# First expert block: row selection split into two column halves over two PSUM banks, with the transposes, row copies, lookups and semaphore counts rearranged around it

A Trainium2 kernel in raw Bass, reviewed for correctness before it was run.

## The reference

~~~python
import math
import jax, jax.numpy as jnp
from jax import lax
import numpy as np
D_MODEL = 1024
BATCH = 1
SEQ = 512
DEPTH = 1
HEAD_DIM = 64
HEADS_PER_GROUP = 4
DILATION_GROUPS = ((128, 1), (512, 4), (2048, 16))
N_GROUPS = len(DILATION_GROUPS)
N_ATTN_HEADS = N_GROUPS * HEADS_PER_GROUP
ATTN_WIDTH = N_ATTN_HEADS * HEAD_DIM
ATTN_OUT_WIDTH = HEADS_PER_GROUP * HEAD_DIM
QUERY_BLOCK = 128
CONV_WIDTH = D_MODEL // 2
CONV_KERNEL = 31
N_BRANCHES = 2
SPLIT_POINTS = (ATTN_WIDTH, 2 * ATTN_WIDTH, 3 * ATTN_WIDTH, 3 * ATTN_WIDTH + 2 * CONV_WIDTH)
IN_COLS = 3 * ATTN_WIDTH + 2 * CONV_WIDTH + N_BRANCHES * D_MODEL
N_BUCKETS = 32
MAX_DISTANCE = 2048
N_EXPERTS = 16
N_EXPERT_GROUPS = 4
EXPERTS_PER_GROUP = N_EXPERTS // N_EXPERT_GROUPS
TOP_K = 2
D_FF_EXPERT = D_MODEL
MOE_BLOCK = 128
ALPHA = (2 * DEPTH) ** 0.25
BETA = (8 * DEPTH) ** -0.25
LN_EPS = 1e-5
kernel_name = "hybrid_dilated_attn_conformer_grouped_moe_deepnorm"
def layer_norm(x, g, b):
    xf = x.astype(jnp.float32)
    mu = xf.mean(-1, keepdims=True)
    var = jnp.square(xf - mu).mean(-1, keepdims=True)
    y = (xf - mu) * lax.rsqrt(var + LN_EPS) * g.astype(jnp.float32) + b.astype(jnp.float32)
    return y.astype(x.dtype)
def t5_bucket(dist):
    max_exact = N_BUCKETS // 2
    n = jnp.maximum(dist, 0)
    nf = jnp.maximum(n, 1).astype(jnp.float32)
    large = max_exact + (jnp.log(nf / max_exact) / math.log(MAX_DISTANCE / max_exact)
                         * (N_BUCKETS - max_exact)).astype(jnp.int32)
    large = jnp.minimum(large, N_BUCKETS - 1)
    return jnp.where(n < max_exact, n, large)
def dilated_group_attention(q, k, v, rel_bias, window, dilation):
    B, S, H, dh = q.shape
    r = dilation
    L = S // r
    W = window // r
    bq = math.gcd(L, QUERY_BLOCK)
    nb = L // bq
    bk = bq + W
    qb = q.reshape(B, nb, bq, r, H, dh)
    pad = ((0, 0), (W, 0), (0, 0), (0, 0), (0, 0))
    kp = jnp.pad(k.reshape(B, L, r, H, dh), pad)
    vp = jnp.pad(v.reshape(B, L, r, H, dh), pad)
    kidx = jnp.arange(nb)[:, None] * bq + jnp.arange(bk)[None, :]
    kb = kp[:, kidx]
    vb = vp[:, kidx]
    qi = jnp.arange(bq)[:, None]
    kj = jnp.arange(bk)[None, :]
    dist = qi + W - kj
    key_pos = (jnp.arange(nb) * bq)[:, None, None] + kj[None] - W
    valid = (dist >= 0) & (dist <= W) & (key_pos >= 0)
    bias = jnp.moveaxis(rel_bias[t5_bucket(dist * r)], -1, 0)
    s = jnp.einsum('bnqchd,bnkchd->bnchqk', qb, kb).astype(jnp.float32) * (dh ** -0.5)
    s = s + bias.astype(jnp.float32)
    s = jnp.where(valid[None, :, None, None], s, -jnp.inf)
    m = s.max(-1, keepdims=True)
    p = jnp.exp(s - m)
    den = p.sum(-1)
    o = jnp.einsum('bnchqk,bnkchd->bnqchd', p / den[..., None], vb.astype(jnp.float32))
    o = o.reshape(B, S, H, dh)
    lse = m[..., 0] + jnp.log(den)
    lse = jnp.transpose(lse, (0, 1, 4, 2, 3)).reshape(B, S, H)
    return o, lse
def conformer_conv(u, conv_w, conv_b, ln_g, ln_b, w_out):
    a, gate = jnp.split(u, 2, axis=-1)
    h = a * jax.nn.sigmoid(gate)
    h = lax.conv_general_dilated(h, conv_w[:, None, :], window_strides=(1,),
                                 padding=[(CONV_KERNEL - 1, 0)],
                                 dimension_numbers=('NWC', 'WIO', 'NWC'),
                                 feature_group_count=CONV_WIDTH) + conv_b
    h = jax.nn.silu(layer_norm(h, ln_g, ln_b))
    return h @ w_out
def gated_mixer(x, w_in, rel_bias, conv_w, conv_b, conv_ln_g, conv_ln_b, w_attn_out, w_conv_out, w_o):
    B, S, _ = x.shape
    proj = x @ w_in
    q, k, v, u, g = jnp.split(proj, list(SPLIT_POINTS), axis=-1)
    q = q.reshape(B, S, N_ATTN_HEADS, HEAD_DIM)
    k = k.reshape(B, S, N_ATTN_HEADS, HEAD_DIM)
    v = v.reshape(B, S, N_ATTN_HEADS, HEAD_DIM)
    outs, lses = [], []
    for gi, (window, dilation) in enumerate(DILATION_GROUPS):
        hs = slice(gi * HEADS_PER_GROUP, (gi + 1) * HEADS_PER_GROUP)
        o, lse = dilated_group_attention(q[:, :, hs], k[:, :, hs], v[:, :, hs],
                                         rel_bias[:, hs], window, dilation)
        outs.append(o)
        lses.append(lse)
    mix_w = jax.nn.softmax(jnp.stack(lses), axis=0)
    attn = jnp.einsum('gbsh,gbshd->bshd', mix_w, jnp.stack(outs))
    attn = attn.reshape(B, S, ATTN_OUT_WIDTH).astype(x.dtype)
    attn_branch = attn @ w_attn_out
    conv_branch = conformer_conv(u, conv_w, conv_b, conv_ln_g, conv_ln_b, w_conv_out)
    gates = jax.nn.sigmoid(g.astype(jnp.float32)).astype(x.dtype).reshape(B, S, N_BRANCHES, D_MODEL)
    merged = gates[:, :, 0] * attn_branch + gates[:, :, 1] * conv_branch
    return merged @ w_o
def grouped_moe(x2d, router_w, w_gu, w_dn):
    N, D = x2d.shape
    probs = jax.nn.softmax((x2d @ router_w).astype(jnp.float32), axis=-1)
    grp = probs.reshape(N, N_EXPERT_GROUPS, EXPERTS_PER_GROUP)
    group_score = lax.top_k(grp, TOP_K)[0].sum(-1)
    g_sel = jnp.argmax(group_score, axis=-1)
    in_group = jnp.take_along_axis(grp, g_sel[:, None, None], axis=1)[:, 0]
    top_vals, top_local = lax.top_k(in_group, TOP_K)
    expert_idx = g_sel[:, None] * EXPERTS_PER_GROUP + top_local
    gate_w = top_vals / top_vals.sum(-1, keepdims=True)
    n_slots = N * TOP_K
    e_flat = expert_idx.reshape(-1).astype(jnp.int32)
    tok = jnp.arange(n_slots) // TOP_K
    counts = jnp.zeros((N_EXPERTS,), jnp.int32).at[e_flat].add(1)
    padded = (counts + MOE_BLOCK - 1) // MOE_BLOCK * MOE_BLOCK
    pad_end = jnp.cumsum(padded)
    pad_start = pad_end - padded
    cnt_start = jnp.cumsum(counts) - counts
    order = jnp.argsort(e_flat, stable=True)
    sorted_e = e_flat[order]
    rank = jnp.arange(n_slots) - cnt_start[sorted_e]
    dest = jnp.zeros((n_slots,), jnp.int32).at[order].set((pad_start[sorted_e] + rank).astype(jnp.int32))
    n_blocks = -(-(n_slots + N_EXPERTS * (MOE_BLOCK - 1)) // MOE_BLOCK)
    buf = jnp.zeros((n_blocks * MOE_BLOCK, D), x2d.dtype).at[dest].set(x2d[tok])
    block_e = jnp.minimum(jnp.searchsorted(pad_end, jnp.arange(n_blocks) * MOE_BLOCK, side='right'),
                          N_EXPERTS - 1)
    def expert_block(args):
        xb, e = args
        a, b = jnp.split(xb @ w_gu[e], 2, axis=-1)
        return (jax.nn.silu(a) * b) @ w_dn[e]
    y_buf = lax.map(expert_block, (buf.reshape(n_blocks, MOE_BLOCK, D), block_e)).reshape(-1, D)
    y_slots = y_buf[dest].reshape(N, TOP_K, D)
    return jnp.einsum('nk,nkd->nd', gate_w.astype(x2d.dtype), y_slots)
def setup_inputs(seed: int = 0) -> dict:
    key = jax.random.key(seed)
    ks = jax.random.split(key, 18)
    f32 = jnp.float32
    def nrm(k, shape, fan_in, scale=1.0):
        return jax.random.normal(k, shape, f32) * (scale * fan_in ** -0.5)
    def gain(k, shape):
        return 1.0 + 0.02 * jax.random.normal(k, shape, f32)
    def small(k, shape):
        return 0.02 * jax.random.normal(k, shape, f32)
    x = jax.random.normal(ks[0], (BATCH, SEQ, D_MODEL), f32)
    w_in = nrm(ks[1], (DEPTH, D_MODEL, IN_COLS), D_MODEL)
    w_in = w_in.at[..., 2 * ATTN_WIDTH:3 * ATTN_WIDTH].multiply(BETA)
    return {
        "x": x,
        "w_in": w_in,
        "w_attn_out": nrm(ks[2], (DEPTH, ATTN_OUT_WIDTH, D_MODEL), ATTN_OUT_WIDTH),
        "w_conv_out": nrm(ks[3], (DEPTH, CONV_WIDTH, D_MODEL), CONV_WIDTH),
        "w_o": nrm(ks[4], (DEPTH, D_MODEL, D_MODEL), D_MODEL, BETA),
        "conv_w": nrm(ks[5], (DEPTH, CONV_KERNEL, CONV_WIDTH), CONV_KERNEL),
        "conv_b": small(ks[6], (DEPTH, CONV_WIDTH)),
        "conv_ln_g": gain(ks[7], (DEPTH, CONV_WIDTH)),
        "conv_ln_b": small(ks[8], (DEPTH, CONV_WIDTH)),
        "ln_mix_g": gain(ks[9], (DEPTH, D_MODEL)),
        "ln_mix_b": small(ks[10], (DEPTH, D_MODEL)),
        "expert_w_gate_up": nrm(ks[11], (DEPTH, N_EXPERTS, D_MODEL, 2 * D_FF_EXPERT), D_MODEL, BETA),
        "expert_w_down": nrm(ks[12], (DEPTH, N_EXPERTS, D_FF_EXPERT, D_MODEL), D_FF_EXPERT, BETA),
        "ln_ffn_g": gain(ks[13], (DEPTH, D_MODEL)),
        "ln_ffn_b": small(ks[14], (DEPTH, D_MODEL)),
        "router_w": nrm(ks[15], (D_MODEL, N_EXPERTS), D_MODEL),
        "rel_bias": 0.5 * jax.random.normal(ks[16], (N_BUCKETS, N_ATTN_HEADS), f32),
    }
def reference(x, w_in, w_attn_out, w_conv_out, w_o, conv_w, conv_b, conv_ln_g, conv_ln_b,
              ln_mix_g, ln_mix_b, expert_w_gate_up, expert_w_down, ln_ffn_g, ln_ffn_b,
              router_w, rel_bias):
    B, S, D = x.shape
    for l in range(DEPTH):
        h = gated_mixer(x, w_in[l], rel_bias, conv_w[l], conv_b[l], conv_ln_g[l], conv_ln_b[l],
                        w_attn_out[l], w_conv_out[l], w_o[l])
        x = layer_norm(ALPHA * x + h, ln_mix_g[l], ln_mix_b[l])
        m = grouped_moe(x.reshape(B * S, D), router_w, expert_w_gate_up[l], expert_w_down[l])
        x = layer_norm(ALPHA * x + m.reshape(B, S, D), ln_ffn_g[l], ln_ffn_b[l])
    return x
_drawn_inputs = setup_inputs
def setup_inputs(seed=0):
    import zlib
    import numpy as np
    out = dict(_drawn_inputs(seed))
    spreads = {}
    factors = {'conv_b': 6.404,
     'conv_ln_g': 25.363,
     'conv_ln_b': 64.631,
     'ln_ffn_g': 20.876,
     'ln_ffn_b': 21.752,
     'rel_bias': 20.761,
     'ln_mix_b': 2.702,
     'w_attn_out': 3.86}
    for name, (base, spread) in spreads.items():
        noise = np.random.default_rng([zlib.crc32(name.encode()), seed]).standard_normal(out[name].shape)
        drawn = base * np.exp(spread * noise) if base else spread * noise
        out[name] = __import__('jax').numpy.asarray(drawn.astype(out[name].dtype))
    for name, factor in factors.items():
        out[name] = (out[name] * factor).astype(out[name].dtype)
    return out
~~~

## The kernel before

This version passed the check below.

Parts that the change does not touch are left out, as marked.

~~~python
from contextlib import ExitStack
import math
import numpy as np
import concourse.bass as bass
from concourse import mybir
F32 = mybir.dt.float32
F32R = mybir.dt.float32r
I32 = mybir.dt.int32
ALU = mybir.AluOpType
ACT = mybir.ActivationFunctionType
AX = mybir.AxisListType
P = 128
D = 1024
S = 512
NT = S // P
KT = D // P
HD = 64
NG = 3
DIL = (1, 4, 16)
HPG = 4
GW = HPG * HD
AW = NG * GW
CW = D // 2
CT = CW // P
TAPS = 31
NBUCKET = 32
MAXDIST = 2048
NE = 16
EG = 4
FF = D
ALPHA = 2.0 ** 0.25
EPS = 1e-5
NEG = -1.0e30
GTW = 384
CH = 2048
CC = CH // KT
RM, HM = 3, 2
RE = 16
AHEAD = 4
LATER = 2
EARLY = (5, 7, 26, 27, 28, 29)
GU, DN = 8, 4
TAB = 32
MAXOV = TAB - 1 - NE
HALF = P // 2
STRIP = 32
STACK = 32 + HPG
PIECES = ((0, 1), (1, 2), (2, 3), (3, 4), (4, 6), (6, 8))
SHARE = (2, 3, 1, 2, 1, 6, 1, 4, 1, 3, 3, 3, 3, 3, 2, 2)
WIDE, HALVED = 5, 7
ROUTER_OPS = 15
BY_PLACE = (0, 1, WIDE, HALVED, 9, 10, 11, 12, 13, 3, 14, 15, 2, 4, 6, 8)
FIXED = NE - 1
SECOND = TAB - 1
SKIP = 8 * S
STEPS = [(i, half) for i in range(FIXED) for half in ((None,) if SHARE[i] <= 3 else (0, 1))]
EXTRA = len(STEPS) - FIXED
def strips_of(i):
    return SHARE[i] if isinstance(i, int) else SHARE[FIXED]
def slots_of(i):
    return STRIP * strips_of(i)
def ring_slot(p):
    return None if p in EARLY else (p - sum(q < p for q in EARLY)) % RE
# ... lines 64 to 72 left out
def gate_bank(j):
    return 0 if isinstance(j, int) and j == 0 else 3
def gates(half):
    return GU if half is None else GU // 2
def downs(half):
    return DN if half is None else DN // 2
def chunk_places():
    gate, down, at = [], [], 0
    for j, (i, half) in enumerate(STEPS):
        gate.append(at)
        at += gates(half)
        if j == 2:
            at += LATER
        if j > 0:
            down.append(at)
            at += downs(STEPS[j - 1][1]) - (LATER if j == 1 else 0)
    return gate, down, at
GATE_AT, DOWN_AT, STATIC = chunk_places()
LATER_AT = GATE_AT[2] + GU
SPLIT = {GATE_AT[j] + c for j, (_, half) in enumerate(STEPS) if half is not None for c in range(gates(half))}
LATE = STATIC - 12 * FIXED
LATE_SLOTS = [ring_slot(STATIC - RE + k) for k in range(12)]
REST_SLOTS = [ring_slot(STATIC - DN + k) for k in range(DN)]
PRESUM = 2
LATE_BANK = 5
def mixer_chunks():
    q0, k0, v0, u0, g0 = 0, AW, 2 * AW, 3 * AW, 3 * AW + 2 * CW
    out = []
    for half in range(2):
        out += [("in", u0 + half * CC), ("in", u0 + CW + half * CC)]
    out += [("in", q0), ("in", k0), ("in", v0)]
    out += [("in", q0 + GW), ("in", k0 + GW), ("vpair", 0), ("vpair", 1)]
    out += [("in", q0 + 2 * GW), ("in", k0 + 2 * GW)]
    out += [("in", g0 + D + c * CC) for c in range(4)]
    out += [("in", g0 + c * CC) for c in range(4)]
    out += [("conv", 0), ("conv", 1), ("attn", 0)]
    out += [("o", c) for c in range(4)]
    return out
CHUNKS = mixer_chunks()
NM = len(CHUNKS)
U_STEPS = range(0, 8)
QKV_STEPS = range(8, 26)
PAIR_STEPS = range(18, 22)
PAIR = 9
G1_STEPS = range(26, 34)
G0_STEPS = range(34, 42)
CONV_STEPS = range(42, 50)
ATTN_STEPS = range(50, 58)
UNITS = NG * NT
UNIT_STEP = [14 + u if u < 4 else 20 + u - 4 if u < 8 else 26 + u - 8 for u in range(UNITS)]
STEP_UNIT = {s: u for u, s in enumerate(UNIT_STEP)}
# ... lines 124 to 148 left out
CONV_PLAN = conv_plan()
STEP_END = [s for s in range(58) if chunk_of_step(s)[2]]
def tokens(row, g, i):
    return row[..., i * P:(i + 1) * P] if g == 0 else row[..., i::4]
def build(nc, x, w_attn_out, w_conv_out, w_o, ln_mix_g, ln_mix_b, expert_w_gate_up, expert_w_down,
# ... lines 154 to 156 left out
    with ctx:
        base = (nc.sbuf_base + 63) // 64 * 64
        KB = 1024
        def at(name, shape, dt, kb):
            return nc.alloc_sbuf_tensor_at(name, shape, dt, offset=base + int(kb * KB)).ap()
        def sem(name):
            return ctx.enter_context(nc.semaphore(name))
# ... lines 164 to 191 left out
        RAW_KB = (184.5, 160, 168.5, 176.5, 152, 40, 48, 32, 0, 16, 56, 72, 64, 80, 8, 24)
# ... lines 193 to 293 left out
        ps = ctx.enter_context(nc.psum_tensor("ps", [P, 8, S], F32)).ap()
        x1n = nc.dram_tensor("x1n", [S, D], F32).ap()
        yd = nc.dram_tensor("yd", [2 * S, D], F32).ap()
        slotd = nc.dram_tensor("slotd", [P * TAB, 3], I32).ap()
        raw_in_m = [sem(f"raw_in_m{s}") for s in range(RM)]
        SHARED = {5: 1, 6: 2, 7: 0}
        raw_in = [raw_in_m[SHARED[s]] if s in SHARED else sem(f"raw_in{s}") for s in range(RE)]
        M_USES = [len(range(SHARED[s] or RM, NM, RM)) if s in SHARED else 0 for s in range(RE)]
# ... lines 302 to 369 left out
        def in_tiles(tile, n):
            kind, _ = CHUNKS[n]
            k = {"in": KT, "vpair": 4, "conv": CT, "attn": 2, "o": 2}[kind]
            return tile.rearrange("p (k c) -> p k c", k=k)
        def rows_of(i):
            n = slots_of(i)
            flat = xt_strip[i % 2] if isinstance(i, int) else xt_strip[1]
# ... lines 377 to 384 left out
        SUM_BANK = (6, 4, 0, 2)
# ... lines 386 to 390 left out
        def _(sp):
# ... lines 392 to 419 left out
            for n in range(1, NM):
                if n > RM:
                    sp.wait_ge(lo_ready, n - RM + 1)
                if n == 2:
                    sp.dma_start(ident, c_square[0]).then_inc(sq_in, 16)
                if n == 12:
                    fetch_ring(0)
# ... lines 427 to 504 left out
        def _(pool):
# ... lines 506 to 521 left out
            pool.wait_ge(m_ready, KT)
            pool.dma_start(x1, x_v).then_inc(xr_in, 16)
            pool.memset(xe[1], 0.0).then_inc(pool_set, 1)
            for t in range(NT):
# ... lines 526 to 530 left out
                pool.wait_ge(ln1_scaled, t + 1)
                pool.dma_start(x1n_v[t], x1[:, t]).then_inc(x1n_out, 16)
            def fetch_rows(dst, index, table, done):
                pool.indirect_dma_start(dst, None, table, bass.IndirectOffsetOnAxis(index, 0),
# ... lines 535 to 546 left out
            def scatter(i):
# ... lines 548 to 552 left out
                elif i == 0:
                    pool.wait_ge(chunk_used, LATER_AT + LATER)
                    for row, v in enumerate((ln_mix_g, ln_mix_b, ln_ffn_g, ln_ffn_b)):
                        pool.dma_start(norm_rows[row * STRIP:row * STRIP + 1], v).then_inc(ln_in, 16)
            pool.wait_ge(pool_set, 3)
            pool.wait_ge(yd_clear, 16 * 2 * NT)
# ... lines 559 to 600 left out
        def _(pe):
# ... lines 602 to 656 left out
            def weighted_values(u):
# ... lines 658 to 671 left out
                mm.then_inc(att_o, 1)
            def values_half(i, part):
                n = PAIR + part
                h_, l_ = in_tiles(hi_m[n % HM], n), in_tiles(lo_m[n % HM], n)
# ... lines 676 to 812 left out
            def logit_strips(t):
                pe.wait_ge(x1T_sb, t + 1)
                for k in range(KT):
                    if t == NT - 1 and k == KT // 2:
                        pe.wait_ge(x1T_sb, t + 2)
                    at_ = slice(k % 4 * STRIP, k % 4 * STRIP + NE)
                    mm = pe.matmul(ps[at_, 2 * t, 0:P], rwg[:, k], x1T[t % 2][:, k * P:(k + 1) * P],
                                   start=(k < 4), stop=(k >= 4))
# ... lines 821 to 826 left out
            for place, (c, t) in enumerate(order):
# ... lines 828 to 843 left out
                for half in range(2):
                    if c == 0:
                        pe.wait_ge(mga, 2 * t + half + 1)
                    col = slice(half * 512, (half + 1) * 512)
                    for k in range(2):
                        kk = 2 * c + k
                        with_hi(ps[:, 2 * t + half], xh[:, kk, tok], h_[:, k, col], xl[:, kk, tok], h_[:, k, col], kk == 0)
                    if opens and half == 0:
                        pe.wait_ge(lo_ready, n + 1)
                    for k in range(2):
                        kk = 2 * c + k
                        mm = with_lo(ps[:, 2 * t + half], xh[:, kk, tok], l_[:, k, col], kk == KT - 1)
                    if (c, t, half) == (3, NT - 1, 0):
                        mm.then_inc(wo_done, 1)
                if c == 3:
                    mm.then_inc(wo_done, 1)
                elif t == NT - 1:
                    mm.then_inc(wo_used, 1)
            def keep_running(times):
                for _ in range(times):
                    pe.matmul(ps[:, 0, 0:P], ident, ones, start=True, stop=True)
            logit_strips(2)
            transpose_z(3)
            router_logits(1)
            router_logits(2)
            keep_running(2)
            logit_strips(3)
            keep_running(1)
            router_logits(3)
            keep_running(13)
            pe.wait_ge(sel_ready, 1)
            pe.matmul(ps[:, 1, 0:(NT + 1) * NE], upper, sel_cnt.rearrange("p t e -> p (t e)"), start=True, stop=False,
                      skip_group_check=True)
            for t in range(NT):
                rest = NT - t
                mm = pe.matmul(ps[:, 1, (t + 1) * NE:(NT + 1) * NE].rearrange("p (t e) -> p t e", e=NE), ones,
                               sel[:, t].unsqueeze(1).to_broadcast([P, rest, NE]), start=False, stop=(rest == 1),
                               skip_group_check=True)
            mm.then_inc(rank_mm, 1)
            keep_running(2)
            n0 = slots_of(0)
            def pick_rows():
                pe.wait_ge(ln1_scaled, NT)
                for t in range(NT):
                    pe.wait_ge(sel_blk, t + 1)
                    for half in range(2):
                        for g in range(n0 // STRIP):
                            q = 2 * half + g
                            mm = pe.matmul(ps[q * STRIP:(q + 1) * STRIP, 6], pe_sel[:, 0, t, g * STRIP:(g + 1) * STRIP],
                                           x1[:, t, half * 512:(half + 1) * 512], start=(t == 0), stop=(t == NT - 1))
                mm.then_inc(row_T, 1)
            def turn_rows(b):
                pe.wait_ge(row_sb, (1, 2, 3, 5)[b])
                pe.transpose(ps[:, 5 + b // 2 * 2, b * P:(b + 1) * P], pick[:, b * P:(b + 1) * P], ident).then_inc(row_T, 1)
            def lookup(t):
                mm = pe.matmul(ps[:, 4, 0:2], pe_sel[:, 1, t], vt[:, t], start=(t == 0), stop=(t == NT - 1))
                if t == NT - 1:
                    mm.then_inc(idx_mm, 1)
            def transpose_rows(i, done):
                n = min(slots_of(i), P)
                if not (isinstance(done, int) and done == 0):
                    pe.wait_ge(hT_ready, done)
                if isinstance(i, int):
                    pe.wait_ge(xe_in[i % 2], (i + 1) // 2 * 16)
                else:
                    pe.wait_ge(xe_late, (i - FIXED + 1) * 16)
                    pe.sem_inc(steps_begun, 1)
                src = xe[i % 2] if isinstance(i, int) else xe[1]
                for k in range(KT):
                    mm = pe.transpose(ps[:, 6 + k // 4, k % 4 * n:(k % 4 + 1) * n], src[0:n, k * P:(k + 1) * P],
                                      ident[0:n, 0:n])
                if isinstance(i, int) and i == WIDE:
                    pe.wait_ge(lnf_sb, 1)
                    pe.wait_ge(second, 16)
                    for k in range(KT):
                        mm = pe.transpose(ps[:, 5, k * HALF:(k + 1) * HALF], xe2[:, k * P:(k + 1) * P],
                                          ident[0:HALF, 0:HALF])
                mm.then_inc(xe_T, 1)
            def gate_chunk(i, c, w, xt, bank):
                cols = [part[:, q * 512:(q + 1) * 512] for part in w for q in range(4 // len(w))]
                cols = [cols[0], cols[2], cols[1], cols[3]]
                for g in range(strips_of(i)):
                    for s in range(4):
                        at_ = slice(s * STRIP, (s + 1) * STRIP)
                        mm = pe.matmul(ps[at_, bank + g], xt[:, c, g * STRIP:(g + 1) * STRIP],
                                       cols[s], start=(c == 0), stop=(c == GU - 1))
                mm.then_inc(chunk_used, 1)
            def half_gate_chunk(i, c, w, xt, bank):
                for k in (2 * c, 2 * c + 1):
                    for g in range(strips_of(i)):
                        for s in range(4):
                            at_ = slice(s * STRIP, (s + 1) * STRIP)
                            col = k % 2 * D + s * 256
                            mm = pe.matmul(ps[at_, bank + g // 2, g % 2 * 256:(g % 2 + 1) * 256],
                                           xt[:, k, g * STRIP:(g + 1) * STRIP], w[:, col:col + 256],
                                           start=(k == 0 and g % 2 == 0), stop=(k == KT - 1), skip_group_check=True)
                mm.then_inc(chunk_used, 1)
            def down_chunk(i, c, w, h):
                for g in range(strips_of(i)):
                    for k in range(2):
                        for o in range(2):
                            at_ = slice((2 * k + o) * STRIP, (2 * k + o + 1) * STRIP)
                            kk = 2 * c + k
                            mm = pe.matmul(ps[at_, g], h[:, g, kk % 4, kk // 4],
# ... lines 948 to 950 left out
            def last_down_chunk(c, w, h):
                for k in (2 * c, 2 * c + 1):
                    for o in range(2):
                        for g in range(SHARE[FIXED]):
                            at_ = slice((2 * o + g) * STRIP, (2 * o + g + 1) * STRIP)
                            col = k % 2 * D + o * 512
                            mm = pe.matmul(ps[at_, LATE_BANK], h[:, g, k % 4, k // 4], w[:, col:col + 512],
                                           start=(k == 0), stop=(k == KT - 1))
                mm.then_inc(chunk_used, 1)
            def half_down_chunk(i, half, c, w, h):
                for k in (2 * c, 2 * c + 1):
                    for g in range(strips_of(i)):
                        for s in range(4):
                            at_ = slice(s * STRIP, (s + 1) * STRIP)
                            col = k % 2 * D + s * 256
                            mm = pe.matmul(ps[at_, g // 2, g % 2 * 256:(g % 2 + 1) * 256],
                                           h[:, g // 2, g % 2 * 2 + k % 2, k // 2], w[:, col:col + 256],
                                           start=(half == 0 and k == 0 and g % 2 == 0), stop=(half == 1 and k == 3),
                                           skip_group_check=True)
                mm.then_inc(chunk_used, 1)
            def transpose_hidden(j, rows):
                pe.wait_ge(he_ready, j + 1)
                pe.wait_ge(xt_ready, rows_at(rows))
                if not isinstance(j, int):
                    pe.sem_inc(steps_begun, 1)
                for g in range(banks_of(j)):
                    for b in range(4):
                        mm = pe.transpose(ps[:, 6 + g // 2, (g % 2 * 4 + b) * HALF:(g % 2 * 4 + b + 1) * HALF],
                                          strip[HALF:P, g, b * P:(b + 1) * P], ident[HALF:P, HALF:P])
                mm.then_inc(he_T, 1)
            def first_block():
                pick_rows()
                pe.wait_ge(sel_blk, NT + 1)
                lookup(0)
                for b in range(3):
                    turn_rows(b)
                    lookup(b + 1)
                for c in range(GU):
                    if c == 1:
                        turn_rows(3)
                    pe.wait_ge(row_sb, c + 5 if c else 4)
                    if c == EARLY[0]:
                        pe.wait_ge(gate_in[0], 32)
                        w = gate_1
                    elif c == EARLY[1]:
                        pe.wait_ge(gate_in[1], 16)
                        w = [gate_0]
                    else:
                        pe.wait_ge(raw_in[ring_slot(c)], landed(c))
                        w = [raw_e[ring_slot(c)]]
                    gate_chunk(0, c, w, rows_of(0), gate_bank(0))
                    if c == GU - 2:
                        pe.wait_ge(row_sb, KT + 4)
                        transpose_rows(1, 0)
                pe.wait_ge(sel_blk, NT + 2)
                for t in range(NT):
                    for k in range(2):
                        mm = pe.matmul(ps[:, 2, 0:3 * TAB], slot_sel[:, t, k],
                                       entries[:, t, k].rearrange("p i c -> p (i c)"),
                                       start=((t, k) == (0, 0)), stop=((t, k) == (NT - 1, 1)))
                mm.then_inc(idx_mm, 1)
            def gate_up(j, between={}, behind=None):
                i, half = STEPS[j]
                pe.wait_ge(xt_ready, rows_at(i))
                if j > 1:
# ... lines 1016 to 1018 left out
                for c in range(gates(half)):
# ... lines 1020 to 1022 left out
                    if half is None:
                        gate_chunk(i, c, [raw_e[slot]], rows_of(i), gate_bank(j))
                    else:
                        half_gate_chunk(i, c, raw_e[slot], rows_of(i), gate_bank(j))
                    if c in between:
                        between[c]()
                if behind is not None:
                    behind()
                if half != 0 and i + 1 < FIXED:
                    transpose_rows(i + 1, j)
            def first_down():
# ... lines 1034 to 1043 left out
            def down(j):
                i, half = STEPS[j]
                pe.wait_ge(hT_ready, j + 1)
                if i > 0 and half != 1:
                    pe.wait_ge(ye_ready, i)
                for c in range(downs(half)):
                    p = DOWN_AT[j] + c
                    slot = ring_slot(p)
                    if j == 1 and c < 2:
                        pe.wait_ge(down_in[c], 16 * (c + 1))
                        parts = down_1 if c else [down_0[:, 0:D], down_0[:, D:]]
# ... lines 1055 to 1064 left out
            USES = [M_USES[s] + sum(ring_slot(q) == s for q in range(STATIC)) for s in range(RE)]
# ... lines 1066 to 1097 left out
            SPREADS = {(WIDE - 1, None): {3: spread_last}, (HALVED, 0): {2: spread_gain},
# ... lines 1099 to 1150 left out
        def _(act):
            def cut(n):
# ... lines 1153 to 1157 left out
                elif n >= HM:
                    act.wait_ge(wo_used, n - HM - 23)
                act.activation(hi_m[n % HM], raw_m[n % RM], ACT.Copy).then_inc(hi_ready, 1)
            def deviation(t, wait, n, done):
                act.wait_ge(wait, n)
# ... lines 1163 to 1165 left out
            for p, (k0, k1) in enumerate(PIECES):
                last = p == len(PIECES) - 1
                act.wait_ge(x_in[p], 16)
                act.activation(xh[:, k0:k1], xr[:, k0:k1], ACT.Copy).then_inc(xh_ready, 1)
                act.activation(in_tiles(hi_m[0], 0)[:, k0:k1], front_w[:, k0:k1], ACT.Copy
                               ).then_inc(hi_ready if last else front_hi, 1)
            def evacuate(s):
# ... lines 1173 to 1179 left out
                elif s in (12, 13):
                    act.activation(vv[0][:, 2 * (s - 12):2 * (s - 12) + 2],
                                   ps[:, s % 2].rearrange("p (i c) -> p i c", i=2), ACT.Copy).then_inc(proj_evac, 1)
                elif s in PAIR_STEPS:
                    act.activation(vv[1][:, s - 18], ps[:, s % 2, 0:GW], ACT.Copy)
                    act.activation(vv[2][:, s - 18], ps[:, s % 2, GW:2 * GW], ACT.Copy).then_inc(proj_evac, 1)
                elif s in QKV_STEPS:
                    g = 0 if s < 12 else 1 if s < 18 else 2
# ... lines 1188 to 1192 left out
                elif s in G1_STEPS:
                    act.activation(sg1[:, s - 26], ps[:, s % 2], ACT.Copy).then_inc(proj_evac, 1)
                elif s in G0_STEPS:
                    if s == 34:
                        act.wait_ge(att_s, UNITS)
                    act.activation(sg0[:, s - 34], ps[:, s % 2], ACT.Copy).then_inc(proj_evac, 1)
            def exponentials(u):
                g, i = divmod(u, NT)
# ... lines 1201 to 1208 left out
            def probs_T(u):
# ... lines 1210 to 1212 left out
                if u >= 1:
                    act.wait_ge(att_o, u)
                act.activation(pT[:, 0:w * S], ps[:, 4:4 + w].rearrange("p a c -> p (a c)"), ACT.Copy).then_inc(pt_evac, 1)
            def outputs_T(u):
                g, i = divmod(u, NT)
                act.wait_ge(att_o, u + 1)
                src = ps[:, 6, 0:2 * P].rearrange("p (m c) -> p m c", m=2)
                act.activation(tokens(oT[:, g], g, i), src, ACT.Copy).then_inc(o_evac, 1)
            for s in range(58):
                n, first, last = chunk_of_step(s)
# ... lines 1223 to 1242 left out
                if s == 37:
                    act.wait_ge(mix_split, 2)
                    for row in (0, 32):
                        act.activation(pairs_r[row:row + HPG], spair, ACT.Copy).then_inc(mix_split, 1)
                if s == 39:
                    act.wait_ge(mixv, 10)
                    act.activation(lsR[0:HPG], lsT, ACT.Copy).then_inc(mix_split, 1)
                    for j in range(CT):
                        act.wait_ge(cb_T, j + 1)
# ... lines 1252 to 1255 left out
                        act.wait_ge(c_silu, j + 1)
                        act.activation(ch[:, j], csil[:, j % 2], ACT.Copy).then_inc(c_hi, 1)
                if s == 41:
                    act.wait_ge(proj_evac, 26)
                    act.activation(sg1, sg1, ACT.Sigmoid).then_inc(sig1, 1)
                if s == 42:
                    for m in range(2):
                        act.wait_ge(aT_sum, m + 1)
                        act.activation(aTh[:, m], oT[:, 0, m], ACT.Copy).then_inc(aT_hi, 1)
                if s == 42:
                    act.wait_ge(proj_evac, 34)
                    act.activation(sg0, sg0, ACT.Sigmoid).then_inc(sig0, 1)
                if s >= 51:
                    act.wait_ge(merged_sum, s - 50)
                    act.activation(xh[:, s - 51], sg1[:, s - 51], ACT.Copy).then_inc(m_hi, 1)
                if s == 57:
                    cut(25)
            act.wait_ge(merged_sum, KT)
            act.activation(xh[:, KT - 1], sg1[:, KT - 1], ACT.Copy).then_inc(m_hi, 1)
            for n in range(26, NM):
                cut(n)
# ... lines 1277 to 1288 left out
            def logits_T(t):
                act.wait_ge(lg_strips, t + 1)
                if t >= 2:
                    act.wait_ge(logits, t - 1)
                act.activation(lgT[t % 2], ps[:, 2 * t, 0:P], ACT.Copy).then_inc(lg_sb, 1)
            def standardise(t):
                act.wait_ge(nmr_ready, t + 1)
                act.activation(x1[:, t], x1[:, t], ACT.Identity, scale=rstd[:, t], bias=nmr[:, t]).then_inc(ln1_scaled, 1)
            deviation(0, lnv, 4, lsd)
            z_T(0)
# ... lines 1299 to 1315 left out
            def silu(j, used):
                act.wait_ge(chunk_used, used)
                if not (isinstance(j, int) and j == 0):
                    act.wait_ge(he_T, j)
                n, bank = banks_of(j), gate_bank(j)
                act.activation(by_tile(strip[HALF:P, 0:n]), by_row(ps[0:HALF, bank:bank + n]), ACT.Silu
                               ).then_inc(silu_done, 1)
            def rows(i):
                act.wait_ge(xe_T, i)
                n = min(slots_of(i), P)
                dst = rows_of(i)
                for k in range(KT):
                    ins = act.activation(dst[:, k, 0:n], ps[:, 6 + k // 4, k % 4 * n:(k % 4 + 1) * n], ACT.Identity,
                                         scale=gb[:, 0, k:k + 1], bias=gb[:, 1, k:k + 1])
                ins.then_inc(xt_ready, 1)
            def output(i, used):
                n = strips_of(i)
                act.wait_ge(chunk_used, used)
                if not (isinstance(i, int) and i == 0):
                    act.wait_ge(ye_ready, i)
                if not isinstance(i, int):
                    act.wait_ge(ye_free, i - FIXED + 2)
                    ins = act.activation(ye[0][0:HALF, 0:512], ps[0:HALF, LATE_BANK], ACT.Copy)
                elif n <= 3:
                    ins = act.activation(strip[0:HALF, 0:n], ps[HALF:P, 0:n], ACT.Copy)
                else:
                    act.wait_ge(y_out[i % 2], i // 2 * 16)
                    for g in range(n):
                        for o in range(2):
                            ins = act.activation(wide_rows(i, g, o),
                                                 ps[o * STRIP:(o + 1) * STRIP, g // 2, g % 2 * 256:(g % 2 + 1) * 256],
                                                 ACT.Copy)
                ins.then_inc(yc_ready, 1)
            n0 = slots_of(0)
            def picked(b):
                act.activation(pick[:, b * P:(b + 1) * P], ps[:, 6, b * P:(b + 1) * P], ACT.Copy).then_inc(row_sb, 1)
            def turned(k):
                act.wait_ge(row_T, k % 4 // 2 * 2 + 3)
                col = k % 4 * P + k // 4 * n0
                act.activation(rows_of(0)[:, k], ps[:, 5 + k % 4 // 2 * 2, col:col + n0], ACT.Identity,
                               scale=gb[:, 0, k:k + 1], bias=gb[:, 1, k:k + 1]).then_inc(row_sb, 1)
            act.wait_ge(row_T, 1)
            act.wait_ge(yd_clear, 16 * 2 * NT)
            picked(0)
            picked(1)
            picked(2)
            turned(0)
            picked(3)
            for k in range(1, KT):
                turned(k)
            act.activation(warm, cst[:, 36:37], ACT.Silu)
            rows(1)
            silu(0, GU)
            for j in range(1, len(STEPS)):
                i, half = STEPS[j]
                if STEPS[j] == (WIDE - 1, None):
                    for row, banks in enumerate(((2, 4), (1, 5))):
                        act.wait_ge(norm_bc, row + 1)
                        for part, bank in enumerate(banks):
                            ins = act.activation(lnf[:, row, part * 512:(part + 1) * 512], ps[:, bank], ACT.Copy)
                    ins.then_inc(lnf_sb, 1)
                silu(j, GATE_AT[j] + gates(half))
                if half != 0 and i + 1 < FIXED:
                    rows(i + 1)
                before, part = STEPS[j - 1]
                if part != 0:
                    output(before, DOWN_AT[j - 1] + downs(part) if j > 1 else LATER_AT + LATER)
            act.wait_ge(tables, 2)
            nblk = act.value_load(eti[0:1, TAB:TAB + 1], min_val=0, max_val=MAXOV) + NE
            with act.Fori(FIXED, nblk) as i:
                rows(i)
                output(i - 1, i * 12 + LATE + DN)
                silu(i + EXTRA, i * 12 + LATE + DN + GU)
            act.activation(warm, cst[:, 36:37], ACT.Sqrt)
            act.wait_ge(chunk_used, nblk * 12)
            act.wait_ge(y_out[1], FIXED // 2 * 16)
            act.activation(ye_last, ps[:, LATE_BANK], ACT.Copy).then_inc(ye_ready, 1)
            for t in range(NT):
                deviation(t, fv, 3 * t + 3, fsd)
                if t + 1 < NT:
                    act.wait_ge(frstd, 3 * t + 3)
                    act.wait_ge(lgv, t + 1)
                    act.activation(ot[t], ot[t], ACT.Copy, scale=rstd[:, t]).then_inc(fin_s, 1)
        @block.vector
        def _(dve):
# ... lines 1401 to 1699 left out
            SQ = [P, NE, NE]
# ... lines 1701 to 1728 left out
            def slot_addresses():
# ... lines 1730 to 1753 left out
                for t in range(NT):
                    for k in range(2):
                        dve.tensor_scalar(slot_sel[:, t, k], iota, slot_of[:, k, t:t + 1], None, ALU.is_equal)
                        ins = dve.scalar_tensor_tensor(entries[:, t, k], iota[:, 0:TAB].unsqueeze(2).to_broadcast(block),
                                                       block_of[:, k, t:t + 1],
                                                       rows[:, t, k].unsqueeze(1).to_broadcast(block),
                                                       ALU.is_equal, ALU.mult)
                ins.then_inc(sel_blk, 1)
            def fill_slots():
                dve.wait_ge(chunk_used, EARLY[0] + 1)
# ... lines 1764 to 1789 left out
            def select(i):
                n = (slots_of(0), P)[i]
                for t in range(NT):
                    ins = dve.tensor_scalar(pe_sel[:, i, t, 0:n], iota[:, 0:n], rank[:, t, i:i + 1],
                                            sel[:, t, i:i + 1], ALU.is_equal, ALU.mult)
                    if i == 0 or t == NT - 1:
                        ins.then_inc(sel_blk, 1)
            def indices():
                dve.wait_ge(idx_mm, 1)
# ... lines 1799 to 1818 left out
            def output(i, used=None):
# ... lines 1820 to 1823 left out
                else:
                    dve.wait_ge(chunk_used, used)
                    dve.wait_ge(ye_free, i - FIXED + 2)
                if isinstance(i, int) and i >= 2:
                    dve.wait_ge(y_out[i % 2], i // 2 * 16)
                if not isinstance(i, int):
                    dve.wait_ge(yc_ready, i + 1)
                    ins = dve.tensor_copy(ye[0][0:HALF, 512:], ps[HALF:P, LATE_BANK])
                elif n <= 3:
                    for g in range(n):
                        for o in range(2):
                            at_ = slice(o * STRIP, (o + 1) * STRIP)
                            ins = dve.tensor_tensor(dst[g * STRIP:(g + 1) * STRIP, o * 512:(o + 1) * 512],
                                                    ps[at_, g], strip[at_, g], ALU.add)
                else:
                    for g in range(n):
                        for o in range(2, 4):
                            ins = dve.tensor_copy(wide_rows(i, g, o),
                                                  ps[o * STRIP:(o + 1) * STRIP, g // 2, g % 2 * 256:(g % 2 + 1) * 256])
                ins.then_inc(ye_ready, 1)
            def second_rows():
                dve.wait_ge(xe_T, WIDE)
                dst = rows_of(WIDE)
                for k in range(KT):
                    ins = dve.tensor_scalar(dst[:, k, P:P + HALF], ps[:, 5, k * HALF:(k + 1) * HALF],
                                            gb[:, 0, k:k + 1], gb[:, 1, k:k + 1], ALU.mult, ALU.add)
                ins.then_inc(xt_ready, 1)
            def gain():
                dve.wait_ge(norm_bc, 3)
                for t in range(NT):
                    for half, bank in enumerate((2, 5)):
                        cols = x1[:, t, half * 512:(half + 1) * 512]
                        ins = dve.tensor_tensor(cols, cols, ps[:, bank], ALU.mult)
                    ins.then_inc(ln1_gain, 1)
            def shift():
                dve.wait_ge(norm_bc, 4)
                dve.wait_ge(ln1_gain, NT)
                for t in range(NT):
                    for half, bank in enumerate((2, 5)):
                        cols = x1[:, t, half * 512:(half + 1) * 512]
                        ins = dve.tensor_tensor(cols, cols, ps[:, bank], ALU.add)
                    ins.then_inc(x1_ready, 1)
                for t in range(NT):
                    dve.wait_ge(x1_ready, t + 1)
                    dve.tensor_scalar(x1[:, t], x1[:, t], ALPHA, None, ALU.mult).then_inc(residual, 1)
            def gate_diagonals():
                dve.wait_ge(second, 32)
                for k in range(2):
                    for t in range(PRESUM, NT):
                        ins = dve.tensor_scalar(gate_diag[:, k, t], ident, gwt[:, k, t:t + 1], None, ALU.mult)
                ins.then_inc(diag_ready, 1)
            select(0)
            select(1)
            order_places()
            fixed_table()
            indices()
            late_blocks()
            gate_weights()
            slot_addresses()
            fill_slots()
            multiply(0)
            hidden(0)
            late_table()
            dve.wait_ge(row_T, 1)
            dve.wait_ge(x1n_out, 16 * NT)
            for j in range(1, len(STEPS)):
                multiply(j)
                if STEPS[j] == (WIDE - 1, None):
                    second_rows()
                hidden(j)
                before, part = STEPS[j - 1]
                if part != 0:
                    output(before)
                if STEPS[j] == (HALVED, 0):
                    gain()
                elif STEPS[j] == (HALVED, 1):
                    shift()
                elif STEPS[j] == (HALVED + 4, None):
                    gate_diagonals()
            dve.wait_ge(tables, 2)
            nblk = dve.value_load(eti[0:1, TAB:TAB + 1], min_val=0, max_val=MAXOV) + NE
            with dve.Fori(FIXED, nblk) as i:
                output(i - 1, i * 12 + LATE + DN)
                multiply(i + EXTRA)
                hidden(i + EXTRA)
            dve.wait_ge(last_in, 32)
            dve.wait_ge(yd_clear, 16 * 2 * NT)
            link(dve.tensor_copy(last_at[:, NT:NT + 1], last_slots[:, 0:1]))
# ... lines 1912 to 1918 left out
            for t in range(PRESUM):
                dve.wait_ge(token_in[t], 16)
                for k in range(2):
                    if k == 1:
                        dve.wait_ge(presum, 2 * t + 1)
                    dve.scalar_tensor_tensor(x1[:, t], yt[t][:, k], gwt[:, k, t:t + 1], x1[:, t], ALU.mult, ALU.add
                                             ).then_inc(presum, 1)
            dve.wait_ge(lnf_sb, 1)
# ... lines 1927 to 2004 left out
_INS = ["x", "w_attn_out", "w_conv_out", "w_o", "ln_mix_g", "ln_mix_b", "expert_w_gate_up", "expert_w_down",
        "ln_ffn_g", "ln_ffn_b", "router_w"]
def kernel(**inputs):
# ... lines 2008 to 2022 left out
    for name, a in [(n, arranged.get(n, inputs[n])) for n in _INS] + laid_out:
        a = np.ascontiguousarray(a)
        arrays[f"in_{name}"] = a
        args.append(nc.dram_tensor(f"in_{name}", a.shape, mybir.dt.from_np(a.dtype), kind="ExternalInput").ap())
    args.append(nc.dram_tensor("out_0", (1, S, D), F32, kind="ExternalOutput").ap())
# ... lines 2028 to 2031 left out
~~~

## The change

The first expert's token rows are picked from `x1` by one-hot matmuls, copied to `pick`, transposed and scaled into `rows_of(0)`. The change makes the pick in two halves of 512 features, each in its own PSUM bank, so that ScalarE can copy and turn the first half while TensorE still picks the second. The four `lookup` matmuls move behind the first gate chunk so that expert work starts earlier. The counts on `row_T` and `row_sb` are renumbered in tables, and more filler matmuls keep TensorE busy while it waits.

~~~diff
--- before.py
+++ after.py
@@ -93,8 +93,10 @@
 LATE = STATIC - 12 * FIXED
 LATE_SLOTS = [ring_slot(STATIC - RE + k) for k in range(12)]
 REST_SLOTS = [ring_slot(STATIC - DN + k) for k in range(DN)]
 PRESUM = 2
+PICK_BANK, TURN_BANK = (6, 3), (5, 7)
+TURN_AT, TURNED_AT = (1, 2, 5, 6), (3, 4, 7, 8, 9, 10, 11, 12)
 LATE_BANK = 5
 def mixer_chunks():
     q0, k0, v0, u0, g0 = 0, AW, 2 * AW, 3 * AW, 3 * AW + 2 * CW
     out = []
@@ -869,9 +871,9 @@
             keep_running(2)
             logit_strips(3)
             keep_running(1)
             router_logits(3)
-            keep_running(13)
+            keep_running(18)
             pe.wait_ge(sel_ready, 1)
             pe.matmul(ps[:, 1, 0:(NT + 1) * NE], upper, sel_cnt.rearrange("p t e -> p (t e)"), start=True, stop=False,
                       skip_group_check=True)
             for t in range(NT):
@@ -879,23 +881,31 @@
                 mm = pe.matmul(ps[:, 1, (t + 1) * NE:(NT + 1) * NE].rearrange("p (t e) -> p t e", e=NE), ones,
                                sel[:, t].unsqueeze(1).to_broadcast([P, rest, NE]), start=False, stop=(rest == 1),
                                skip_group_check=True)
             mm.then_inc(rank_mm, 1)
-            keep_running(2)
+            keep_running(3)
             n0 = slots_of(0)
             def pick_rows():
                 pe.wait_ge(ln1_scaled, NT)
-                for t in range(NT):
-                    pe.wait_ge(sel_blk, t + 1)
-                    for half in range(2):
-                        for g in range(n0 // STRIP):
-                            q = 2 * half + g
-                            mm = pe.matmul(ps[q * STRIP:(q + 1) * STRIP, 6], pe_sel[:, 0, t, g * STRIP:(g + 1) * STRIP],
-                                           x1[:, t, half * 512:(half + 1) * 512], start=(t == 0), stop=(t == NT - 1))
-                mm.then_inc(row_T, 1)
+                for half in range(2):
+                    for t in range(NT):
+                        if half == 0:
+                            pe.wait_ge(sel_blk, t + 1)
+                        for part in range(2):
+                            for g in range(n0 // STRIP):
+                                q = 2 * part + g
+                                col = half * 512 + part * 256
+                                mm = pe.matmul(ps[q * STRIP:(q + 1) * STRIP, PICK_BANK[half], 0:256],
+                                               pe_sel[:, 0, t, g * STRIP:(g + 1) * STRIP], x1[:, t, col:col + 256],
+                                               start=(t == 0), stop=(t == NT - 1))
+                        if half == 1 and t == 1:
+                            turn_rows(0)
+                            turn_rows(1)
+                    mm.then_inc(row_T, 1)
             def turn_rows(b):
-                pe.wait_ge(row_sb, (1, 2, 3, 5)[b])
-                pe.transpose(ps[:, 5 + b // 2 * 2, b * P:(b + 1) * P], pick[:, b * P:(b + 1) * P], ident).then_inc(row_T, 1)
+                pe.wait_ge(row_sb, TURN_AT[b])
+                pe.transpose(ps[:, TURN_BANK[b // 2], b * P:(b + 1) * P], pick[:, b * P:(b + 1) * P], ident
+                             ).then_inc(row_T, 1)
             def lookup(t):
                 mm = pe.matmul(ps[:, 4, 0:2], pe_sel[:, 1, t], vt[:, t], start=(t == 0), stop=(t == NT - 1))
                 if t == NT - 1:
                     mm.then_inc(idx_mm, 1)
@@ -980,16 +990,15 @@
                 mm.then_inc(he_T, 1)
             def first_block():
                 pick_rows()
                 pe.wait_ge(sel_blk, NT + 1)
-                lookup(0)
-                for b in range(3):
-                    turn_rows(b)
-                    lookup(b + 1)
                 for c in range(GU):
                     if c == 1:
+                        turn_rows(2)
                         turn_rows(3)
-                    pe.wait_ge(row_sb, c + 5 if c else 4)
+                        for t in range(NT):
+                            lookup(t)
+                    pe.wait_ge(row_sb, TURNED_AT[c])
                     if c == EARLY[0]:
                         pe.wait_ge(gate_in[0], 32)
                         w = gate_1
                     elif c == EARLY[1]:
@@ -1347,22 +1356,26 @@
                                                  ACT.Copy)
                 ins.then_inc(yc_ready, 1)
             n0 = slots_of(0)
             def picked(b):
-                act.activation(pick[:, b * P:(b + 1) * P], ps[:, 6, b * P:(b + 1) * P], ACT.Copy).then_inc(row_sb, 1)
+                act.activation(pick[:, b * P:(b + 1) * P], ps[:, PICK_BANK[b // 2], b % 2 * P:(b % 2 + 1) * P], ACT.Copy
+                               ).then_inc(row_sb, 1)
             def turned(k):
-                act.wait_ge(row_T, k % 4 // 2 * 2 + 3)
-                col = k % 4 * P + k // 4 * n0
-                act.activation(rows_of(0)[:, k], ps[:, 5 + k % 4 // 2 * 2, col:col + n0], ACT.Identity,
+                b = k // 4 * 2 + k % 2
+                act.wait_ge(row_T, (2, 3, 5, 6)[b])
+                col = b * P + k % 4 // 2 * n0
+                act.activation(rows_of(0)[:, k], ps[:, TURN_BANK[b // 2], col:col + n0], ACT.Identity,
                                scale=gb[:, 0, k:k + 1], bias=gb[:, 1, k:k + 1]).then_inc(row_sb, 1)
             act.wait_ge(row_T, 1)
             act.wait_ge(yd_clear, 16 * 2 * NT)
             picked(0)
             picked(1)
+            turned(0)
+            turned(1)
+            act.wait_ge(row_T, 4)
             picked(2)
-            turned(0)
             picked(3)
-            for k in range(1, KT):
+            for k in range(2, KT):
                 turned(k)
             act.activation(warm, cst[:, 36:37], ACT.Silu)
             rows(1)
             silu(0, GU)
@@ -1883,9 +1896,9 @@
             fill_slots()
             multiply(0)
             hidden(0)
             late_table()
-            dve.wait_ge(row_T, 1)
+            dve.wait_ge(row_T, 4)
             dve.wait_ge(x1n_out, 16 * NT)
             for j in range(1, len(STEPS)):
                 multiply(j)
                 if STEPS[j] == (WIDE - 1, None):
~~~

## The check

The check is the build for the chip, then a run in the instruction-level simulator with its race detector on. The run must end, and the outputs must be finite and agree with the reference within bounds. The ways it can end:

A. it passes
B. a data race: two accesses to the same memory (SBUF, PSUM or DRAM) that nothing orders, a PSUM bank conflict among them
C. a semaphore race: a wait that different increments can meet, or an increment or clear that is not ordered with a wait and can change what the wait sees
D. deadlock or hang: instructions wait on each other for ever, whether the build finds the cycle, the simulator stops, or the run times out
E. NaN or inf turns up in an output or on the way
F. wrong values: finite, but they differ from the reference by more than the check allows
G. a read of memory that was never written or still holds another tile's data, or an access out of bounds
H. the build refuses the kernel: no space, an operand or instruction that the hardware rules do not allow, or a check of the builder such as low-precision accumulation
I. the chip stops the program with an error

## The review, before the run

**Layout.** `n0` is 64, so `q = 2 * part + g` covers the four 32-row strips. Row `part*64 + slot` of half `h` holds features `h*512 + part*256 + 0..255`. After `picked(b)`, block `b` holds feature tile k = 4*(b//2) + 2*part + b%2. `turned` inverts this with `b = k // 4 * 2 + k % 2` and `col = b * P + k % 4 // 2 * n0`. For k=6 that gives b=2, part 1, which is right.

**row_T counts.** All increments come from TensorE in order: half 0 gives 1, turns 0 and 1 give 2 and 3, half 1 gives 4, turns 2 and 3 give 5 and 6. The table `(2, 3, 5, 6)[b]` names the transpose that produces each block. VectorE's `dve.wait_ge(row_T, 4)` still means every pick matmul has read `x1` before `gain` overwrites it.

**row_sb counts.** ScalarE's order is picked 0, 1 (1, 2), turned 0, 1 (3, 4), picked 2, 3 (5, 6), turned 2..7 (7..12). `TURN_AT` and `TURNED_AT` match, and the total of 12 still equals `KT + 4` for `transpose_rows(1, 0)`.

**Deadlock.** TensorE stops inside half 1 for row_sb 1 and 2, which need only row_T 1 and `yd_clear`. ScalarE's wait for row_T 4 needs only those turns and the remaining picks. Turns 2 and 3 come after gate chunk 0, which needs row_sb 3. `lookup` now follows chunk 0, but `indices` and the gather are needed only at chunk 6. No cycle is found.

**Accumulation groups.** Each bank and quadrant has one open group with `start=(t == 0)`. The turns issued in the middle of half 1 go to bank 5, so they do not clear bits of bank 3.

**Bank 3.** Its earlier users precede `sel_blk` and `ln1_scaled` as far as the shown code tells. `gate_up(1)` writes it again only after `xt_ready`, which ScalarE raises after `picked(3)`. Bank 6 is read by `picked(0)` and `picked(1)` while TensorE writes bank 3, so those two are apart.

**Banks 5 and 7, the least trusted place.** Turns 0 and 1 both write bank 5 on all 128 partitions, in columns 0..127 and 128..255. Turns 2 and 3 both write bank 7. The old `turned` waited for `k % 4 // 2 * 2 + 3`, which is 3 or 5. Under the old numbering, that meant both transposes of the bank were finished before ScalarE read any of it.

The new `act.wait_ge(row_T, (2, 3, 5, 6)[b])` waits for one transpose only. `turned(0)` starts at row_T 2, after `picked(1)`. `turn_rows(1)` starts at row_sb 2, which is `picked(1)` itself. Nothing orders `turned(0)` against `turn_rows(1)`. ScalarE reads bank 5 columns 0..63 on all partitions while TensorE may write columns 128..255 of the same bank and the same quadrants.

The overlap is likely in time too. If turn 0 finishes early, both can start once `picked(1)` is done. If it finishes late, turn 1 follows it directly while `turned(0)` begins.

The pattern recurs in bank 7. `turned(4)` starts at row_T 5, and `turn_rows(3)` needs only row_sb 6, already reached.

The bytes are disjoint, so this is no value overlap. The Trainium skill, page "PSUM — Partial Sum Buffer", says that two engines in the same bank and 32-partition quadrant collide even at different columns, and that the hardware does not arbitrate. A detector that treats PSUM by bank reports this pair.

**Other points.** `keep_running` writes only bank 0 as before. `pick` blocks are each written once, and their last reader is still at c == 1. `pe_sel` and `vt` are read later than before, and their next writers are ordered as far as shown. The one-hot sums are unchanged numerically. Hidden waits on `row_T` or `row_sb` cannot be excluded, but none is seen.

Chances: A 0.16, B 0.75, C 0.02, D 0.02, E 0.01, F 0.02, G 0.01, H 0.01, I 0.00.

Forecast: B

## The result

The version failed with a data race.

~~~text
PsumBankConflict: PSUM bank conflict (core 0): Activation READ(ps) and the earlier PE WRITE(ps) both use PSUM bank 5, partitions 0-31, and nothing orders them: the earlier instruction is PE instruction #1744 and engine Activation is only synchronized with PE instructions through #1743. Two engines may not access one 2048-byte PSUM bank within the same 32-partition quadrant at the same time, reads included and whether or not their bytes overlap (here partitions 0-127 on PE and 0-127 on Activation): the bank is one single-ported RAM per partition and the hardware does not arbitrate. On trn2 the NEFF runs to completion and NRT reports TRAINIUM_NC_ERROR_TYPE_PSUM_COLLISION (NRT_EXEC_COMPLETED_WITH_ERR, code 1004), a colliding read can return corrupted data and a colliding Activation or DVE write is mostly dropped; measured for every pairing of a PE write, an Activation read or write and a DVE read or write in one block, clean across quadrants and across banks. Order the two with a semaphore wait, or put them on different banks. (neuron-cc's scheduler fences such pairs, in a pass concourse does not run; Tile serializes the accesses to each PSUM bank.)
Prior Instruction I-3798 :  PE Matmult wait:S[row_sb]>=2 out=[dt.float32@ps_set+2688:[[4096, 128], [1, 128]]] in=[dt.float32@ident_142_set:[[128, 128], [1, 128]], dt.float32@pick_112_set+128:[[512, 128], [1, 128]]] start_tensor_calc=True stop_tensor_calc=True is_transpose=True tile_size=(128, 128) tile_position=(0, 0)  update:S[row_T]++1
Current Instruction I-7357 : ACT Activation wait:S[row_T]>=2 out=[dt.float32@xt_strip0_131_set:[[768, 128], [1, 64]]] in=[dt.float32@ps_set+2560:[[4096, 128], [1, 64]], dt.float32@gb_173_set+8:[[16, 128], [1, 1]], dt.float32@gb_173_set:[[16, 128], [1, 1]], 0] func=ActivationFunctionType.Identity  update:S[row_sb]++1
~~~

## The repair

A later version passed the same check. Against the failing version:

~~~diff
--- before.py
+++ after.py
@@ -1355,19 +1355,19 @@
                                                  ps[o * STRIP:(o + 1) * STRIP, g // 2, g % 2 * 256:(g % 2 + 1) * 256],
                                                  ACT.Copy)
                 ins.then_inc(yc_ready, 1)
             n0 = slots_of(0)
             def picked(b):
                 act.activation(pick[:, b * P:(b + 1) * P], ps[:, PICK_BANK[b // 2], b % 2 * P:(b % 2 + 1) * P], ACT.Copy
                                ).then_inc(row_sb, 1)
             def turned(k):
                 b = k // 4 * 2 + k % 2
-                act.wait_ge(row_T, (2, 3, 5, 6)[b])
+                act.wait_ge(row_T, (3, 6)[b // 2])
                 col = b * P + k % 4 // 2 * n0
                 act.activation(rows_of(0)[:, k], ps[:, TURN_BANK[b // 2], col:col + n0], ACT.Identity,
                                scale=gb[:, 0, k:k + 1], bias=gb[:, 1, k:k + 1]).then_inc(row_sb, 1)
             act.wait_ge(row_T, 1)
             act.wait_ge(yd_clear, 16 * 2 * NT)
             picked(0)
             picked(1)
             turned(0)
             turned(1)
~~~

## Why

The fault is the new wait table in `turned`, used together with transposes that share a bank. `TURN_BANK[b // 2]` puts transposes 0 and 1 both in bank 5, in columns 0..127 and 128..255, on all 128 partitions. `act.wait_ge(row_T, (2, 3, 5, 6)[b])` makes ScalarE wait for the transpose whose bytes it reads and for no later one.

**Matching the message to the code**
- The `ps` view has 8 banks of 512 fp32 per partition. Offset 2688 is 5 × 512 + 128, so the PE write is in bank 5 from column 128.
- That write reads `pick` from column 128 and waits for `row_sb` 2. It is `turn_rows(1)`, since `TURN_AT[1]` is 2.
- Offset 2560 is bank 5, column 0, 64 columns wide. The read waits for `row_T` 2 and takes the scale from `gb` column 0. It is `turned(0)`.
- `row_T` 2 is raised by `turn_rows(0)`, the instruction just before `turn_rows(1)` on TensorE. This fits the message: ScalarE is synchronised through #1743 and the conflicting write is #1744.

**Order of events**
1. The first half of the pick raises `row_T` to 1. ScalarE runs `picked(0)` and `picked(1)`, which raise `row_sb` to 1 and 2.
2. `turn_rows(0)` needs `row_sb` 1 and raises `row_T` to 2.
3. `turn_rows(1)` needs `row_sb` 2, given by `picked(1)`. `turned(0)` follows `picked(1)` in ScalarE's program and needs `row_T` 2.

Both instructions in step 3 may now run together. Neither waits for the other, and both use bank 5 on partitions 0-127. The bytes differ, but the message says that overlap of bytes does not matter.

The version before the change was free of this. Its `k % 4 // 2 * 2 + 3` gave 3 or 5, which under its numbering meant both transposes of a bank had finished. The new table replaced a wait per bank by a wait per block.

Bank 7 has the same shape. `turned(4)` waits for `row_T` 5, which is `turn_rows(2)`, while `turn_rows(3)` needs only `row_sb` 6. The output shown names bank 5 alone, so a report for bank 7 was not seen.

**The repair**
It changes one line, to `act.wait_ge(row_T, (3, 6)[b // 2])`. Now `turned(0)` starts only after `turn_rows(1)` has raised `row_T` to 3, and `turned(4)` only after `turn_rows(3)` has raised it to 6. The increments sit on the transposes themselves, so this is a real order and a cure.

It brings no deadlock. `turn_rows(1)` needs `row_sb` 2 and `turn_rows(3)` needs `row_sb` 6, and both counts are reached by `picked` copies that stand earlier in ScalarE's program than the reads. The repaired version passed the same check.

Only `turned(0)` and `turned(4)` were exposed. `turned(1)` and `turned(5)` already waited for 3 and 6, and the later reads of each bank follow them in program order.

The repair leaves the `keep_running` counts, the moved `lookup` calls, `PICK_BANK`, `TURN_AT`, `TURNED_AT` and VectorE's `row_T` 4 as they were. `TURN_AT[1]` does release `turn_rows(1)`, but its value 2 is the one used before the change.

**Not settled:** whether correcting only the bank 5 entry would have passed (not run), and how often the two accesses would truly meet in time.

## On a chip

Yes, if the two accesses meet in time, which the code permits but no chip run shows. The Trainium skill's page "PSUM — Partial Sum Buffer" reports that a TensorE write against a ScalarE read in one bank and quadrant, even at disjoint columns, ends the run with status 1004, and that colliding reads mostly return wrong data; here that could spoil feature tile 0 of the first expert's rows, and tile 4 by the like pair in bank 7.

## The review in hindsight

The review was right in letter, bank and instruction pair. The deciding step was to ask what the old wait had guaranteed: "both transposes of the bank were finished before ScalarE read any of it". Set beside the new table, this showed at once that `turned(0)` waits for one of the bank's two writers.

It then took the other direction and found that `turn_rows(1)` is let go by `picked(1)`, which stands before `turned(0)`, so no order runs back either. It also did not stop at "The bytes are disjoint", which would have closed the matter wrongly, and it found the twin pair in bank 7, which the repair covers as well.

The counts of `row_T` and `row_sb` that it worked out agree with the waits printed in the message. No real flaw is seen.

## What to carry to other kernels

When a change makes waits finer so that a consumer can start sooner, list every access to the PSUM bank and quadrants being read, reads by other engines included, not only the writer of the bytes being read. Each such access on another engine must be finished before the read or held back until after it, because two engines in one bank and 32-partition quadrant collide even at different columns. When semaphore counts are renumbered, write down what the old wait value guaranteed per bank, and check that the new value still does.
